# A change to a kernel

A Trainium2 kernel in raw Bass. Each change is traced through the code before it is run; then its result is given, and at the end why.

## The inputs

From the reference program:

~~~python
D_MODEL = 1024
BATCH = 1
SEQ = 512
DEPTH = 1
DEC_BATCH = 8
DEC_SEQ = 4
PAST_LEN = 4096
PAGE_SIZE = 128
GLA_HEADS = 4
GLA_DV = D_MODEL // (2 * GLA_HEADS)
GLA_DK = GLA_DV // 2
GLA_RANK = 16
GLA_TAU = 16.0
GLA_CHUNK = 64
GLA_WIDTH = GLA_HEADS * GLA_DV
NSA_HEADS = 8
NSA_KV_HEADS = 2
NSA_GROUP = NSA_HEADS // NSA_KV_HEADS
NSA_HEAD_DIM = D_MODEL // (2 * NSA_HEADS)
NSA_WIDTH = NSA_HEADS * NSA_HEAD_DIM
CMP_BLK = 32
CMP_STRIDE = 16
CMP_HIDDEN = 2 * NSA_HEAD_DIM
SLC_BLK = 64
SLC_TOP_N = 16
WINDOW = 512
NSA_QBLK = 64
FORCE_BONUS = 1e4
NEG = -1e30
MIX_WIDTH = GLA_WIDTH + NSA_WIDTH
D_FF = -(-8 * D_MODEL // (3 * 256)) * 256
ALPHA = (2 * DEPTH) ** 0.25
BETA = (8 * DEPTH) ** -0.25
KV_W = 2 * NSA_KV_HEADS * NSA_HEAD_DIM
IN_SIZES = (GLA_HEADS * GLA_DK, GLA_HEADS * GLA_DK, GLA_WIDTH, GLA_RANK, GLA_WIDTH,
            NSA_WIDTH, KV_W, KV_W, KV_W, 3 * NSA_HEADS)
IN_WIDTH = sum(IN_SIZES)
IN_SPLITS = tuple(int(v) for v in np.cumsum(IN_SIZES)[:-1])
~~~

The reference program's inputs, by name, type and shape:

~~~text
x_prompt: float32 [1, 512, 1024]
x_sample: float32 [8, 4, 1024]
state_gla: float32 [1, 8, 4, 64, 128]
cache_cmp_kv: float32 [1, 320, 128, 2, 2, 64]
cache_slc_kv: float32 [1, 320, 128, 2, 2, 64]
cache_win_kv: float32 [1, 8, 512, 2, 2, 64]
page_table: int32 [8, 32]
c_prompt: float32 [1, 1024]
c_sample: float32 [8, 1024]
ln_in_g: float32 [1024]
ln_in_b: float32 [1024]
w_ada: float32 [1, 1024, 6144]
b_ada: float32 [1, 6144]
w_in: float32 [1, 1024, 2856]
gla_w_a2: float32 [1, 16, 256]
gla_b_a: float32 [1, 256]
gla_norm_g: float32 [1, 128]
cmp_pe: float32 [1, 32, 2, 64]
cmp_w1: float32 [1, 2, 2048, 128]
cmp_b1: float32 [1, 2, 128]
cmp_w2: float32 [1, 2, 128, 64]
w_o: float32 [1, 1024, 1024]
ln1_g: float32 [1, 1024]
ln1_b: float32 [1, 1024]
w_ffn_in: float32 [1, 1024, 5632]
w_ffn_out: float32 [1, 2816, 1024]
ln2_g: float32 [1, 1024]
ln2_b: float32 [1, 1024]
~~~

## The kernel

This version passes the check below. Parts that the changes do not touch are left out, as marked.

~~~python
from contextlib import ExitStack
import concourse.bass as bass
from concourse import mybir
ALU = mybir.AluOpType
ACT = mybir.ActivationFunctionType
F32 = mybir.dt.float32
I32 = mybir.dt.int32
U32 = mybir.dt.uint32
AX = mybir.AxisListType
P = 128
D = 1024
KD = D // P
LP = 512
TT = LP // P
DB, DS = 8, 4
LS = DB * DS
NT = LP + LS
# ... lines 18 to 22 left out
GH, DK, DV = 4, 64, 128
RANK, TAU = 16, 16.0
CH = 32
NCH = LP // CH
NH, G, R, HD = 8, 2, 4, 64
ROWS = G * R * DS
KVW = 2 * G * HD
# ... lines 30 to 32 left out
SPAN = PAST // P
SEG = 16
NSEG = PAST // SEG
NCS = NSEG - 1
NSEGP = LP // SEG
NCP = NSEGP - 1
HID = 128
JP = SEG // 2
NB = PAST // 64 + 1
NEG = -1e30
GELU_A, GELU_C = 0.7978845608028654, 0.044715
ZQG, ZKG, ZVG, ZRG, ZQN, ZKV = 0, 2, 4, 8, 12, 16
ZT = 22
MISC = RANK + 3 * NH
C_WIN, C_XW, C_XS, C_SLC, C_CMP = 0, WIN, WIN + DS, WIN + 2 * DS, WIN + 2 * DS + PAST
C_ALL = C_CMP + NCS + 1
NPT = 4 + SPAN + 2 + 2
# ... lines 50 to 59 left out
def build(nc, a, out):
    (y_t, gla_p, gla_s, cmp_p, cmp_s, slc_p, slc_s, win_p, win_s) = out
    gate_scr = nc.dram_tensor("gate_scr", (LS, R, G, 3), F32, kind="Internal").ap()
    with ExitStack() as ctx:
# ... lines 64 to 66 left out
        def sem(name):
            if name not in sems:
                sems[name] = ctx.enter_context(nc.semaphore(name))
            return sems[name]
        RX = sb("trunk", [P, KD * NT])
        RM = sb("mixreg", [P, KD * NT])
        RZ = sb("zreg", [P, ZT * NT])
        W1 = sb("w1", [P, 2, 2, JP, HID])
        RR = sb("ringreg", [P, RING * SLOT])
        RC = sb("creg", [P, SPAN * KVW])
        RS = sb("sreg", [P, SPAN * KVW + 4 * KVW])
        X = RX[:, :].rearrange("p (k t) -> p k t", k=KD)
        XC = RM[:, :].rearrange("p (k t) -> p k t", k=KD)
        MIXT = XC
        U = RC[:, 0:KD * NT].rearrange("p (k t) -> p k t", k=KD)
        SQ = RS[:, 0:KD * NT].rearrange("p (k t) -> p k t", k=KD)
        Z = RZ[:, :].rearrange("p (k t) -> p k t", k=ZT)
# ... lines 84 to 88 left out
        ident = sb("ident", [P, P])
# ... lines 90 to 97 left out
        w2 = sb("w2", [P, 2, HD])
        pe_t = sb("pe_t", [P, 2, 2, JP])
        cb1 = sb("cb1", [P, 2])
        cbias = sb("cbias", [P, 2])
        wa2 = sb("wa2", [RANK, GH * DK])
        ba = sb("ba", [P, 2])
        gng = sb("gng", [P, 1])
# ... lines 105 to 128 left out
        PS = ctx.enter_context(nc.psum_tensor("PS", [P, 8, 512], F32))
# ... lines 130 to 135 left out
        ada_rows = [RS[0:NC, 4352 + b * 2 * P:4352 + (b + 1) * 2 * P] for b in range(2)]
        VW = DV * GH + 3 * KVW
        VT = RS[:, 0:(TT + 1) * VW].rearrange("p (t c) -> p t c", t=TT + 1)
        S1 = RS[:, (TT + 1) * VW:(TT + 1) * VW + (NCH + 1) * P].rearrange("p (c v) -> p c v", c=NCH + 1)
        GW = 2 * NT
        LA, BC, DM, DL = (RR[:, i * GW:(i + 1) * GW].rearrange("p (h t) -> p h t", h=2) for i in range(4))
        ATT = RR[:, 2 * GW:2 * GW + 16 * P].rearrange("p (h t i) -> p h t i", h=GH, t=TT)
        SQG = RR[:, 0:GH * NT].rearrange("p (h t) -> p h t", h=GH)
        S0 = RR[:, 4 * GW:4 * GW + 2 * DB * P].rearrange("p (h b v) -> p h b v", h=2, b=DB)
        KE = RR[:, 6400:6400 + (TT + 1) * 256].rearrange("p (t c) -> p t c", t=TT + 1)
        ATTS = RR[0:LS, 7680:7680 + GH * LS].rearrange("p (h i) -> p h i", h=GH)
        E = [RC[:, i * GW:(i + 1) * GW].rearrange("p (h t) -> p h t", h=2) for i in range(4)]
        TH = RC[:, 0:GH * NT].rearrange("p (h t) -> p h t", h=GH)
        S0P = RC[:, 4 * GW:4 * GW + (NCH + 1) * P].rearrange("p (c v) -> p c v", c=NCH + 1)
        SST = [S0P, S1]
        VMB = RC[0:LS, 6528:6528 + DB * P].rearrange("p (b v) -> p b v", b=DB)
        rmask = RC[:, 7552:7552 + NT]
# ... lines 153 to 166 stand in the diff
        qcur = RR[:, 5120:5120 + 2 * LP].rearrange("p (r t) -> p r t", r=2)
        pst = RR[:, 6144:6144 + 2 * 8].rearrange("p (b k j) -> p b k j", b=2, k=4)
        gpc = RR[:, 6160:6160 + 2 * TT * 6].rearrange("p (r t c) -> p r t c", r=2, t=TT)
        PCW = R * TT * NCP
        pc = RR[:, 6208:6208 + G * PCW]
        pcst = RR[:, 7200:7200 + 3 * G * R * TT].rearrange("p (k j) -> p k j", k=3)
        CB = RC[:, :].rearrange("p (e s c x) -> p e s c x", e=2, s=SEG, c=2)
        SBF = RS[:, 0:SPAN * KVW]
        SBV = SBF.rearrange("p (t c x) -> p t c x", t=SPAN, c=2)
        WBF = RS[:, SPAN * KVW:SPAN * KVW + 4 * KVW]
        WBV = WBF.rearrange("p (t c x) -> p t c x", t=4, c=2)
        XTS = RR[:, :].rearrange("p (u g n) -> p u g n", u=16, g=G)
        KT = RZ[:, 0:SPAN * P]
        KTW = RZ[:, 4096:4096 + WIN]
        PSC = RZ[0:ROWS, 4608:4608 + C_ALL]
        PTS = RZ[:, 4608 + C_ALL:4608 + C_ALL + NPT * ROWS].rearrange("p (n r) -> p n r", r=ROWS)
        o_ = 4608 + C_ALL + NPT * ROWS
        kcT = RZ[:, o_:o_ + NSEG]
        vc = sb("vc", [P, 2, P])
        hgx = RZ[:, o_ + NSEG:o_ + NSEG + 2 * NCS]
        osb = RZ[0:ROWS, o_ + NSEG + 2 * NCS:o_ + NSEG + 2 * NCS + P]
        assert o_ + NSEG + 2 * NCS + P <= ZT * NT
        HXS = sb("hxs", [P, 2 * NCS])
        def seg_src(u, h, g):
            return PS[g * HD:(g + 1) * HD, u % 2, h * 2 * P:(h + 1) * 2 * P].rearrange("p (e n) -> p e n", e=2)
        def seg_dst(u, h, g):
            return XTS[h * HD:(h + 1) * HD, u, g, :].rearrange("p (n e) -> p e n", e=2)
        def matmul(o, lhsT, rhs, start, stop, **kw):
            return nc.tensor.matmul(o, lhsT, rhs, start=start, stop=stop, **kw)
        block = ctx.enter_context(nc.Block())
        @block.sync
        def _(sp):
# ... lines 199 to 231 left out
            sp.wait_ge(sem("rows_ready"), 3 * (TT + 1))
            for o, c in ((cmp_p, 512), (slc_p, 768), (win_p, 1024)):
                sp.dma_start(o.rearrange("(t p) c -> p t c", p=P), VT[:, 0:TT, c:c + KVW]).then_inc(sem("kv_out"), 16)
            for o, c in ((cmp_s, 512), (slc_s, 768)):
                sp.dma_start(o, VT[0:LS, TT, c:c + KVW]).then_inc(sem("kv_out"), 16)
# ... lines 237 to 243 left out
            for g in range(G):
# ... lines 245 to 247 left out
            sp.wait_ge(sem("gla_scan"), 2 * NCH)
            for h in range(2):
                sp.dma_start(gla_p[2 * h:2 * h + 2].rearrange("h k v -> (h k) v"),
                             SST[h][:, NCH, :]).then_inc(sem("gla_out"), 16)
            for h in range(2):
                sp.wait_ge(sem("gla_snew"), h + 1)
# ... lines 254 to 266 stand in the diff
                else:
                    sp.wait_ge(sem("zs"), 6)
                sp.dma_start(WBF, a["win"][bass.ds(b, 1)].rearrange("o (p t) c -> p (o t c)", p=P)).then_inc(sem("win_in"), 16)
                sp.dma_start(VX[:, 0, :], win_s[bass.ds(b, 1), WIN - DS:WIN, P:KVW].rearrange("o q c -> (o q) c")).then_inc(sem("win_in"), 16)
                sp.dma_start(VX[:, 1, :], slc_s.rearrange("(b q) c -> b q c", q=DS)[bass.ds(b, 1), :, P:KVW].rearrange("o q c -> (o q) c")).then_inc(sem("win_in"), 16)
# ... lines 272 to 284 left out
        def _(pool):
# ... lines 286 to 290 left out
            fill(ident[:, :], 0.0)
# ... lines 292 to 335 left out
            nc.gpsimd.memset(rmask[:, 0:LP].rearrange("p (c i) -> p c i", i=CH)[:, :, 0:1], 0.0).then_inc(sem("rmask"), 1)
            pool.wait_ge(sem("rmask"), 1)
# ... lines 338 to 351 stand in the diff
                    pool.wait_ge(sem("seg_t"), 16 * b)
                    pool.wait_ge(sem("slc_in"), 16 * b)
                nc.gpsimd.indirect_dma_start(out=RC[:, :], out_offset=None, in_=a["cmp"],
# ... lines 355 to 365 left out
        def _(pe):
# ... lines 367 to 412 left out
            def in_turn(i, first, last_turn):
                for k in range(RING):
                    n = S_IN + 2 * k
                    slot_ready_in_turn(n, i)
                    if last_turn and k == RING - 1:
                        pe.wait_ge(sem("dense_free"), ZT + 1)
                        wm = ring[n % RING][:, 0:KD * MISC].rearrange("p (k c) -> p k c", k=KD)
                        project(lambda c: wm[:, c, :], 0, U, MISC).then_inc(sem("weights_used"), 2)
                    else:
                        for f in range(2):
                            pe.wait_ge(sem("dense_free"), i * 8 + 2 * k + f + 1)
                            project(lambda c: wslot[n % RING][:, c, f * P:(f + 1) * P], f, U).then_inc(sem("weights_used"), 1)
                    slot_ready_in_turn(n + 1, i)
                    if k:
                        pe.wait_ge(sem("ada_row"), i * 4 + N_ADA1 + k)
                        if k == 1:
                            pe.wait_ge(sem("mod_free"), i + 3)
# ... lines 430 to 438 left out
            pe.wait_ge(sem("dense_free"), ZT + 1 + 2)
            pe.wait_ge(sem("mod_free"), 6)
            src = [ZVG + i for i in range(4)] + [ZKV + i for i in range(6)]
            for t in range(TT + 1):
                n = P if t < TT else LS
                cols = slice(t * P, t * P + n)
                if t >= 2:
                    pe.wait_ge(sem("rows_ready"), 3 * (t - 1))
                bank = 4 * (t % 2)
                for q, z in enumerate(src):
                    last = nc.tensor.transpose(PS[0:n, bank + q // 4, (q % 4) * P:(q % 4 + 1) * P], Z[:, z, cols], ident[:, :])
                    if q == 3 or q == 7:
                        last.then_inc(sem("rows_t"), 1)
                nc.tensor.transpose(PS[0:n, bank + 2, 256:256 + MISC], zM[:, cols], ident[0:MISC, 0:MISC]).then_inc(sem("rows_t"), 1)
            pe.wait_ge(sem("rows_ready"), 3 * (TT + 1))
            pe.wait_ge(sem("w1_in"), 16)
            for c in range(2):
                for n in range(2 * JP):
                    last = matmul(PS[:, 6, c:c + 1], W1[:, c, n // JP, n % JP, :], pe_t[:, c, n // JP, n % JP:n % JP + 1],
                                  n == 0, n == 2 * JP - 1)
            last.then_inc(sem("pe_bias"), 1)
            for h in range(2):
# ... lines 461 to 466 stand in the diff
                for t in range(TT):
                    for c in range(4):
                        cols = slice(t * P + c * CH, t * P + (c + 1) * CH)
                        matmul(PS[c * CH:(c + 1) * CH, h % 2, (hp * TT + t) * CH:(hp * TT + t + 1) * CH],
                               E[1][lo:lo + DK, hp, cols], E[0][lo:lo + DK, hp, cols], True, True)
# ... lines 472 to 477 stand in the diff
                    last = nc.tensor.transpose(PS[0:n, 4 + t // 2, ((t % 2) * 2 + h) * P:((t % 2) * 2 + h + 1) * P],
# ... lines 479 to 484 stand in the diff
                for c in range(4):
                    for t in range(TT):
# ... lines 487 to 492 left out
            pe.wait_ge(sem("gla_scan"), 2 * NCH)
            pe.wait_ge(sem("s0_in"), 16)
            for h in range(GH):
                hp, lo = h // 2, (h % 2) * DK
                matmul(PS[:, 4 + h % 2, h * LS:(h + 1) * LS], VT[0:LS, TT, h * DV:(h + 1) * DV], ATTS[:, h, :], True, False, skip_group_check=True)
                for b in range(DB):
                    c = slice(LP + b * DS, LP + (b + 1) * DS)
# ... lines 500 to 506 stand in the diff
                    for c in range(4):
# ... lines 508 to 514 stand in the diff
                for s in range(2):
# ... lines 516 to 530 stand in the diff
                    last = nc.tensor.transpose(PS[:, u % 2, n * P:(n + 1) * P], CB[:, n % 2, 2 * j + n // 2, c, :], ident[:, :])
                last.then_inc(sem("seg_t"), 1)
            def compress(b, u, xt, n):
                c, j = u // JP, u % JP
                for m in range(2):
# ... lines 536 to 568 stand in the diff
                        n = (r * TT + j) * NCP
                        last = matmul(PS[:, g, n:n + NCP], Z[g * HD:(g + 1) * HD, ZQN + r, j * P:(j + 1) * P],
                                      kcTp[g * HD:(g + 1) * HD, :], True, True)
            last.then_inc(sem("nsa_cs"), 1)
            pe.wait_ge(sem("nsa_cp"), 1)
            for h in range(G * R):
                for j in range(TT):
                    n = (h * TT + j) * NCP
                    last = nc.tensor.transpose(PS[0:NCP, h, j * P:(j + 1) * P], pc[:, n:n + NCP], ident[:, :])
                last.then_inc(sem("nsa_ct"), 1)
            def scores(i, t):
                j, g = t // 2 % TT, t % 2
                lo, w = g * HD, (j + 1) * P
                q = qcur[lo:lo + HD, t // 8, j * P:(j + 1) * P]
                if t >= 2:
                    pe.wait_ge(sem("nsa_exp"), i * 32 + 2 * (t - 1))
                matmul(PS[:, 2 * g, 0:w], q, Z[lo:lo + HD, ZKV + 2, 0:w], True, True)
                matmul(PS[:, 2 * g + 1, 0:w], q, Z[lo:lo + HD, ZKV + 4, 0:w], True, True).then_inc(sem("nsa_sc"), 1)
            def turned(i, t):
                j, pb = t // 2 % TT, PB[t % 3]
                for q in range(2):
                    pe.wait_ge(sem("nsa_p"), i * 32 + 2 * t + q + 1)
                    for k in range(j + 1):
                        last = nc.tensor.transpose(PS[:, 6 + q, k * P:(k + 1) * P],
                                                   pb[:, q * LP + k * P:q * LP + (k + 1) * P], ident[:, :])
# ... lines 594 to 605 left out
            pe.wait_ge(sem("nsa_cte"), G * R)
# ... lines 607 to 651 left out
            def turn(b):
                nc.tensor.transpose(PS[:, 7, 3 * P:3 * P + ROWS], osb, ident[0:ROWS, 0:ROWS]).then_inc(sem("o_t"), 1)
# ... lines 654 to 724 left out
            for k in range(N_O):
                slot_ready(S_O, 0, k)
                for f in range(2):
                    pe.wait_ge(sem("res_free"), 2 * k + f + 1)
                    project(lambda c: wslot[(S_O + k) % RING][:, c, f * P:(f + 1) * P], f, MIXT).then_inc(sem("weights_used"), 1)
# ... lines 730 to 769 left out
        def _(act):
            step = [0]
            def link(ins):
                step[0] += 1
                ins.then_inc(sem("act_step"), 1)
                act.wait_ge(sem("act_step"), step[0])
            def ln_act(nth, g, last=False):
# ... lines 777 to 780 left out
                nc.scalar.activation(rstd[:, :], rstd[:, :], ACT.Sqrt).then_inc(sem("ln_rstd"), 1)
                for k in range(KD):
                    act.wait_ge(sem("ln_h"), nth * KD + k + 1)
                    nc.scalar.activation(X[:, k, :], XC[:, k, :], ACT.Identity, bias=lnv[:, 2 * nth + 1, k:k + 1],
                                         scale=lnv[:, 2 * nth, k:k + 1]).then_inc(sem("ln_x"), 1)
            act.wait_ge(sem("consts_in"), 144)
            nc.scalar.activation(cth[:, :, :], cs[:, :, :], ACT.Tanh, scale=0.5).then_inc(sem("c_tanh"), 1)
            ln_act(0, 0)
            def copy_tiles(i, n):
                for t in range(n):
                    act.wait_ge(sem("weights_used"), i * 16 + 2 * (S_IN + t // 2 * 2) + t % 2 + 1)
                    nc.scalar.activation(Z[:, bass.ds(i * 8 + t, 1), :].rearrange("p o (h t) -> p (o h) t", h=2), dense[t % 2], ACT.Copy).then_inc(sem("dense_free"), 1)
# ... lines 793 to 796 left out
            nc.scalar.activation(halves(zM[:, :]), dense[0][0:MISC], ACT.Copy).then_inc(sem("dense_free"), 1)
            for t in range(TT + 1):
                n = P if t < TT else LS
                bank = 4 * (t % 2)
                for q, w in ((0, 512), (1, 512), (2, 256)):
                    act.wait_ge(sem("rows_t"), 3 * t + q + 1)
                    if q == 2:
                        nc.scalar.activation(GT[0:n, t, :], PS[0:n, bank + 2, 256:256 + MISC], ACT.Copy).then_inc(sem("gt"), 1)
                    nc.scalar.activation(VT[0:n, t, q * 512:q * 512 + w], PS[0:n, bank + q, 0:w], ACT.Copy).then_inc(sem("rows_ready"), 1)
            act.wait_ge(sem("gt"), TT + 1)
            nc.scalar.activation(GT[:, 0:TT, RANK:MISC], GT[:, 0:TT, RANK:MISC], ACT.Tanh, scale=0.5).then_inc(sem("gates_tanh"), 1)
            nc.scalar.activation(GT[0:LS, TT, RANK:MISC], GT[0:LS, TT, RANK:MISC], ACT.Tanh, scale=0.5).then_inc(sem("gates_tanh"), 1)
            for h in range(2):
                act.wait_ge(sem("decay_x"), h + 1)
                link(nc.scalar.activation(halves(DM[:, h, :]), stat[h], ACT.Abs, bias=ba[:, h:h + 1]))
            link(nc.scalar.activation(DL[:, :, :], DM[:, :, :], ACT.Exp, scale=-1.0))
            nc.scalar.activation(DM[:, :, :], DL[:, :, :], ACT.Ln, bias=1.0).then_inc(sem("decay_ln"), 1)
# ... lines 814 to 848 stand in the diff
                act.wait_ge(sem("nsa_ct"), h + 1)
                nc.scalar.activation(PCT[:, h, :], PS[0:NCP, h, :], ACT.Copy).then_inc(sem("nsa_cte"), 1)
            for r in range(R):
                act.wait_ge(sem("nsa_cv"), r + 1)
                nc.scalar.activation(MIXT[:, 4 + r, 0:LP], PS[:, r, :], ACT.Copy).then_inc(sem("nsa_co"), 1)
            def exponentials(i, t):
# ... lines 855 to 859 left out
                for q in range(2):
                    nc.scalar.activation(PB[t % 3][:, q * LP:q * LP + w], PS[:, 2 * g + q, 0:w], ACT.Exp, scale=HD ** -0.5,
                                         bias=pst[:, g, 1, q:q + 1], accum_out=pst[:, g, 2, q:q + 1]).then_inc(sem("nsa_exp"), 1)
            with act.Fori(0, R // 2) as i:
                act.wait_ge(sem("nsa_out"), i * 16 + 1)
                for h in range(2):
                    nc.scalar.activation(qcur[:, h, :], Z[:, bass.ds(i * 2 + ZQN + h, 1), 0:LP].rearrange("p o t -> p (o t)"),
                                         ACT.Copy).then_inc(sem("nsa_q"), 1)
                exponentials(i, 0)
                for t in range(16):
# ... lines 870 to 875 left out
                    for q in range(2):
                        act.wait_ge(sem("nsa_pt"), i * 32 + 2 * t + 1 + q)
                        nc.scalar.activation(pt[:, 4 * q * P:4 * q * P + w], PS[:, 6 + q, 0:w], ACT.Copy).then_inc(sem("nsa_ptev"), 1)
            def exp_part(b, q):
# ... lines 880 to 882 left out
                nc.scalar.activation(v, v, ACT.Exp, bias=smx[:, 1, 1:2], accum_out=pmx[:, 1, q:q + 1]).then_inc(sem("sc_exp"), 1)
            def seg_copy(b, u):
                act.wait_ge(sem("seg_t"), b * 16 + u + 1)
                for h in range(2):
                    nc.scalar.activation(seg_dst(u, h, 0), seg_src(u, h, 0), ACT.Copy).then_inc(sem("seg_ev"), 1)
            def batch(b, waited):
# ... lines 889 to 891 left out
                for g in range(G):
                    nc.scalar.activation(qbd[g * HD:(g + 1) * HD, g, :, :], zS[g * HD:(g + 1) * HD, 0:R, bass.ds(b * DS, DS)],
                                         ACT.Copy).then_inc(sem("batch_q"), 1)
                nc.scalar.activation(knew[:, :, :], zS[:, 4:6, bass.ds(b * DS, DS)], ACT.Copy).then_inc(sem("batch_q"), 1)
# ... lines 896 to 903 left out
                nc.scalar.activation(HXS[:, :], PS[:, 2, 0:2 * NCS], ACT.Identity, bias=cbias[:, 0:1]).then_inc(sem("cmp_hx"), 1)
# ... lines 905 to 907 left out
                nc.scalar.activation(hgx[:, :], hgx[:, :], ACT.Tanh, scale=GELU_A).then_inc(sem("cmp_tanh"), 1)
# ... lines 909 to 911 left out
                nc.scalar.activation(kcT[:, 0:NCS], PS[:, 4, 0:NCS], ACT.Copy, scale=0.5).then_inc(sem("cmp_kev"), 1)
# ... lines 913 to 918 left out
                nc.scalar.activation(HXS[:, :], PS[:, 3, 0:2 * NCS], ACT.Identity, bias=cbias[:, 1:2]).then_inc(sem("cmp_hx"), 1)
                for n in range(9):
                    act.wait_ge(sem("kt_t"), b * 9 + n + 1)
                    dst = KT[:, (n - 1) * 512:n * 512] if n else KTW
                    nc.scalar.activation(dst, PS[:, n % 2, :], ACT.Copy).then_inc(sem("kt_ev"), 1)
                act.wait_ge(sem("cmp_poly"), b * 2 + 2)
                nc.scalar.activation(hgx[:, :], hgx[:, :], ACT.Tanh, scale=GELU_A).then_inc(sem("cmp_tanh"), 1)
                act.wait_ge(sem("sc_max"), b * 3 + 2)
                v = PSC[:, C_WIN:C_WIN + WIN + DS]
                nc.scalar.activation(v, v, ACT.Exp, bias=smx[:, 1, 0:1], accum_out=smx[:, 2, 0:1]).then_inc(sem("sc_exp"), 1)
# ... lines 929 to 934 left out
            for k in range(KD):
                nc.scalar.activation(X[:, k, :], X[:, k, :], ACT.Copy, scale=ALPHA).then_inc(sem("x_alpha"), 1)
            ln_act(1, 2)
            act.wait_ge(sem("ln_u"), 2 * (KD + 1))
            for k in range(KD):
                nc.scalar.activation(X[:, k, :], X[:, k, :], ACT.Copy, scale=ALPHA).then_inc(sem("x_alpha"), 1)
            def gate(i, n):
                for k in range(n):
                    act.wait_ge(sem("weights_used"), i * 8 + 2 * S_F1 + 2 * k + 1)
                    act.wait_ge(sem("h_ready"), i * RING + k + 1)
                    nc.scalar.activation(halves(SQ[:, k % 2, :]), dense[0], ACT.Tanh, scale=0.5).then_inc(sem("gate_th"), 1)
# ... lines 946 to 951 left out
        def _(dve):
            step = [0]
            def link(ins):
                step[0] += 1
                ins.then_inc(sem("dve_step"), 1)
                dve.wait_ge(sem("dve_step"), step[0])
# ... lines 958 to 990 left out
            def mod_copy(i, t, c, bank):
                dve.wait_ge(sem("ada_t"), i * 4 + t)
                nc.vector.tensor_tensor(mod[:, bass.ds(c, 1), :, :].rearrange("p o k c -> p (o k) c"), pmods(bank),
                                        bada[:, bass.ds(c, 1), :].rearrange("p o k -> p (o k)").unsqueeze(2).to_broadcast([P, KD, NC]),
                                        ALU.add).then_inc(sem("mod_free"), 1)
            dve.sem_inc(sem("mod_free"), 1)
            dve.sem_inc(sem("dense_free"), 2)
# ... lines 998 to 1017 left out
            dve.wait_ge(sem("mod_free"), 3)
# ... lines 1019 to 1030 left out
            link(nc.vector.tensor_single_scalar(pmod[:, :], pidx[:, :], 3, op=ALU.bitwise_and))
            link(nc.vector.tensor_copy(pmodf[:, :], pmod[:, :]))
# ... lines 1033 to 1036 left out
            for q in range(DS):
                link(nc.vector.tensor_scalar(smx[:, 0, 0:1], pmodf[0:ROWS, 0:1], float(q), NEG, ALU.is_ge, ALU.mult))
                link(nc.vector.tensor_copy(wpen[:, q * P:q * P + 1], smx[:, 0, 0:1]))
                link(nc.vector.tensor_scalar(smx[:, 0, 1:2], pmodf[0:ROWS, 0:1], float(q), NEG, ALU.is_lt, ALU.mult))
                link(nc.vector.tensor_copy(wpen[:, WIN + q:WIN + q + 1], smx[:, 0, 1:2]))
                link(nc.vector.tensor_copy(wpen[:, WIN + DS + q:WIN + DS + q + 1], smx[:, 0, 1:2]))
            link(nc.vector.tensor_copy(VMB[:, :, 0:DS], bmask[:, :].unsqueeze(2).to_broadcast([LS, DB, DS])))
            link(nc.vector.tensor_tensor(smask[:, :].rearrange("p (b q) -> p b q", q=DS), smask[:, :].rearrange("p (b q) -> p b q", q=DS),
# ... lines 1045 to 1049 left out
            with dve.Fori(0, TURNS - 1) as i:
                turn_rows(i)
# ... lines 1052 to 1057 stand in the diff
            dve.wait_ge(sem("pe_bias"), 1)
            nc.vector.tensor_tensor(cbias[:, :], PS[:, 6, 0:2], cb1[:, :], ALU.add).then_inc(sem("cbias"), 1)
            dve.wait_ge(sem("decay_ln"), 1)
            for h in range(2):
                link(nc.vector.tensor_scalar(halves(LA[:, h, :]), stat[h], ba[:, h:h + 1], 0.0, ALU.add, ALU.min))
            link(nc.vector.tensor_tensor(LA[:, :, :], LA[:, :, :], DM[:, :, :], ALU.subtract))
            dve.wait_ge(sem("rmask"), 2)
            for h in range(2):
                link(nc.vector.tensor_tensor_scan(BC[:, h, :], rmask, LA[:, h, :], 0.0, ALU.mult, ALU.add))
            nc.vector.memset(S0P[:, 0, :], 0.0).then_inc(sem("gla_sums"), 1)
            nc.vector.memset(S1[:, 0, :], 0.0)
            for lo, hi, n, w in ((0, LP, NCH, CH), (LP, NT, DB, DS)):
# ... lines 1070 to 1076 left out
            dec = gdec[:, :, 0:NCH]
            decs = gdec[:, :, NCH:NCH + DB]
            nc.vector.tensor_copy(dec, E[2][:, :, CH - 1:LP:CH]).then_inc(sem("gla_dec"), 1)
            nc.vector.tensor_copy(decs, E[2][:, :, LP + DS - 1:NT:DS]).then_inc(sem("gla_dec"), 1)
            dve.wait_ge(sem("gla_dec"), 2)
            for n, z in ((0, ZQG), (1, ZKG), (2, ZQG), (3, ZKG)):
# ... lines 1083 to 1088 stand in the diff
                for c in range(4):
                    rows = slice(c * CH, (c + 1) * CH)
                    nc.vector.tensor_tensor(
                        RR[rows, 2 * GW:2 * GW + 16 * P].rearrange("p (a b t i) -> p a b t i", a=2, b=2, t=TT)[:, :, h2, :, rows],
                        PS[rows, h2, 0:256].rearrange("p (a t i) -> p a t i", a=2, t=TT),
                        gmask[rows, :].unsqueeze(1).unsqueeze(1).to_broadcast([CH, 2, TT, CH]), ALU.mult).then_inc(sem("gla_attm"), 1)
# ... lines 1095 to 1100 stand in the diff
                    nc.vector.scalar_tensor_tensor(out=SST[h][:, c + 1, :], in0=SST[h][:, c, :], scalar=dec[:, h, c:c + 1],
                                                   in1=PS[:, 4 - 4 * h + c % 4, (c // 4) * P:(c // 4 + 1) * P],
                                                   op0=ALU.mult, op1=ALU.add).then_inc(sem("gla_scan"), 1)
                    dve.wait_ge(sem("gla_scan"), h * NCH + c + 1)
            for h in range(GH):
# ... lines 1106 to 1109 left out
                if h % 2 == 1:
# ... lines 1111 to 1114 left out
                        last = nc.vector.scalar_tensor_tensor(out=S0[:, hp, b, :], in0=S0[:, hp, b, :], scalar=decs[:, hp, b:b + 1],
                                                              in1=PS[:, 6 + b // 4, (b % 4) * P:(b % 4 + 1) * P], op0=ALU.mult, op1=ALU.add)
# ... lines 1117 to 1141 stand in the diff
            tiles_ = [P, G * R * TT, NCP]
            for g in range(G):
                link(nc.vector.scalar_tensor_tensor(
                    out=pc[:, g * PCW:(g + 1) * PCW].rearrange("p (r n) -> p r n", r=R), in0=PS[:, g, 0:PCW].rearrange("p (r n) -> p r n", r=R),
                    scalar=HD ** -0.5, in1=pcp.rearrange("p t n -> p (t n)").unsqueeze(1).to_broadcast([P, R, TT * NCP]),
                    op0=ALU.mult, op1=ALU.add))
            link(nc.vector.tensor_reduce(pcst[:, 0, :], by_tile, AX.X, ALU.max))
            link(nc.vector.tensor_scalar(pcst[:, 0, :], pcst[:, 0, :], 0.9 * NEG, None, ALU.max))
            nc.vector.tensor_tensor(by_tile, by_tile, pcst[:, 0, :].unsqueeze(2).to_broadcast(tiles_), ALU.subtract).then_inc(sem("nsa_cx"), 1)
            dve.wait_ge(sem("nsa_ce"), 1)
            link(nc.vector.tensor_reduce(pcst[:, 1, :], by_tile, AX.X, ALU.add))
            link(nc.vector.tensor_scalar(pcst[:, 1, :], pcst[:, 1, :], 1e-30, None, ALU.max))
            link(nc.vector.reciprocal(pcst[:, 1, :], pcst[:, 1, :]))
            for g in range(G):
                n = slice(g * R * TT, (g + 1) * R * TT)
                gate_c = GT[:, 0:TT, RANK:MISC].rearrange("p t (r c) -> p r t c", r=R)[:, :, :, 3 * g:3 * g + 1].rearrange("p r t o -> p r (t o)")
                link(nc.vector.tensor_tensor(pcst[:, 2, n].rearrange("p (r t) -> p r t", r=R), pcst[:, 1, n].rearrange("p (r t) -> p r t", r=R),
                                             gate_c, ALU.mult))
            nc.vector.tensor_tensor(by_tile, by_tile, pcst[:, 2, :].unsqueeze(2).to_broadcast(tiles_), ALU.mult).then_inc(sem("nsa_cp"), 1)
            for h in range(1, G * R, 2):
                dve.wait_ge(sem("nsa_ct"), h + 1)
                nc.vector.tensor_copy(PCT[:, h, :], PS[0:NCP, h, :]).then_inc(sem("nsa_cte"), 1)
# ... lines 1164 to 1167 left out
            with dve.Fori(0, R // 2) as i:
# ... lines 1169 to 1171 left out
                    ins.then_inc(sem("dve_step"), 1)
                    dve.wait_ge(sem("dve_step"), i * PER + base + count[0])
                for h in range(2):
                    lk(nc.vector.tensor_copy(gpc[:, h, :, :], GT[:, 0:TT, bass.ds(i * 12 + RANK + 6 * h, 6)]))
                def prepare(t):
# ... lines 1177 to 1183 left out
                    nc.vector.tensor_scalar(st[:, 1, :], st[:, 0, :], -HD ** -0.5, None, ALU.mult).then_inc(sem("nsa_max"), 1)
# ... lines 1185 to 1195 left out
                def output(t):
# ... lines 1197 to 1199 left out
                    nc.vector.tensor_tensor(o, o, PS[g * HD:(g + 1) * HD, 4 + g, 0:P], ALU.add).then_inc(sem("nsa_out"), 1)
# ... lines 1201 to 1212 left out
            for r in range(R):
                nc.vector.tensor_scalar(zS[:, r, :], Z[:, ZQN + r, LP:NT], HD ** -0.5, None, ALU.mult).then_inc(sem("zs"), 1)
            nc.vector.tensor_copy(zS[:, 4, :], Z[:, ZKV + 4, LP:NT]).then_inc(sem("zs"), 1)
            nc.vector.tensor_copy(zS[:, 5, :], Z[:, ZKV + 2, LP:NT]).then_inc(sem("zs"), 1)
# ... lines 1217 to 1259 left out
                    ins.then_inc(sem("dve_step"), 1)
                    dve.wait_ge(sem("dve_step"), b * SPER + sbase + count[0])
# ... lines 1262 to 1351 left out
            for f in range(KD):
# ... lines 1353 to 1364 left out
                nc.vector.tensor_tensor(x[:, LP:NT], x[:, LP:NT], rstd[:, 0:LS], ALU.add).then_inc(sem("x_res"), 1)
# ... lines 1366 to 1368 left out
            dve.wait_ge(sem("mod_free"), 7)
# ... lines 1370 to 1385 left out
            with dve.Fori(0, KD // 2) as i:
                for f in range(2):
# ... lines 1388 to 1400 left out
                    nc.vector.tensor_tensor(x[:, LP:NT], x[:, LP:NT], rstd[:, 0:LS], ALU.add).then_inc(sem("x_res"), 1)
# ... lines 1402 to 1459 left out
~~~

## The check

Each version is built for the chip and then run in the instruction-level simulator with its race detector on. The run must end, and the outputs must be finite and agree with the reference within bounds. A version can fail by a data race, a semaphore race, a deadlock, NaN or inf, wrong values, a read of memory that it has not written, or a refusal by the build. The simulator fills memory that was never written with NaN and refuses most reads of bytes that still belong to an earlier tile. The race detector takes semaphore waits and drains, with what follows from them, as order. Queue order serves between TensorE's matmuls and transposes, except in the row-tile case below; on another engine it does not order a compute instruction's write after an earlier compute instruction's read, whatever the distance. It also counts as data races, when nothing orders them, two engines on one PSUM bank and 32-partition quadrant, reads included; two matmuls from different row tiles of one tiling mode into one bank and quadrant; and two Pool instructions in which different Q7 cores both read or both write the same 16 partitions, the cores being counted from each operand's start partition. A wait on an engine's compute instruction covers its earlier compute instructions. Most reads of SBUF or PSUM bytes last written under another tensor's name are refused, padding included.

## Change 1, to the kernel above

~~~diff
--- before.py
+++ after.py
@@ -153,14 +153,13 @@
         gmask = sb("gmask", [P, CH])
         smask = sb("smask", [LS, LS])
         bmask = sb("bmask", [LS, DB])
-        CP = RC[0:NSEGP, 0:SEG * KVW]
-        CPV = CP.rearrange("p (c g j x) -> p c g j x", c=2, g=G, j=JP)
-        XTP = RZ[:, 0:16 * 64].rearrange("p (u g n) -> p u g n", u=16, g=G)
-        HX = RZ[:, 1024:1024 + 62 * 2].rearrange("p (c g n) -> p c g n", c=2, g=G)
-        HG = RZ[:, 1152:1152 + 62 * 2].rearrange("p (c g n) -> p c g n", c=2, g=G)
-        kcTp = RZ[:, 1280:1280 + NCP]
-        vcp = RZ[0:NCP, 1312:1312 + P]
-        pcp = RZ[:, 1440:1440 + TT * NCP].rearrange("p (t n) -> p t n", t=TT)
+        XTP = RM[:, 4 * NT:4 * NT + 16 * 64].rearrange("p (u g n) -> p u g n", u=16, g=G)
+        HX = RM[:, 4 * NT + 1024:4 * NT + 1024 + 62 * 2].rearrange("p (c g n) -> p c g n", c=2, g=G)
+        HG = RM[:, 4 * NT + 1152:4 * NT + 1152 + 62 * 2].rearrange("p (c g n) -> p c g n", c=2, g=G)
+        o_ = (TT + 1) * VW + (NCH + 1) * P
+        kcTp = RS[:, o_:o_ + NCP]
+        vcp = RS[0:NCP, o_ + 32:o_ + 32 + P]
+        pcp = RS[:, o_ + 160:o_ + 160 + TT * NCP].rearrange("p (t n) -> p t n", t=TT)
         PCT = RZ[0:NCP, 2048:2048 + G * R * LP].rearrange("p (h t) -> p h t", h=G * R)
         PB = [RR[:, b * 1024:(b + 1) * 1024] for b in range(3)]
         PTB = [RR[:, 3072 + b * 1024:3072 + (b + 1) * 1024] for b in range(2)]
@@ -254,13 +253,7 @@
                 sp.dma_start(gla_s[:, 2 * h:2 * h + 2].rearrange("b h k v -> (h k) b v"),
                              S0[:, h]).then_inc(sem("gla_out"), 16)
             sp.wait_ge(sem("kv_out"), 16 * (5 + DB))
-            sp.wait_ge(sem("gla_done"), GH)
             sp.wait_ge(sem("gla_out"), 64)
-            for c in range(2):
-                for g in range(G):
-                    o = (c * G + g) * HD
-                    sp.dma_start(CP[:, o * SEG:(o + HD) * SEG].rearrange("p (s d) -> p s d", s=SEG),
-                                 cmp_p.rearrange("(n s) x -> n s x", s=SEG)[:, :, o:o + HD]).then_inc(sem("segp_in"), 16)
             def batch(b, waited):
                 if waited:
                     sp.wait_ge(sem("pv_done"), b)
@@ -338,14 +331,14 @@
             nc.gpsimd.memset(rmask[:, LP:NT].rearrange("p (c i) -> p c i", i=DS)[:, :, 0:1], 0.0).then_inc(sem("rmask"), 1)
             pool.wait_ge(sem("ln_mean"), 1)
             pool.dma_start(W1[:], a["w1"]).then_inc(sem("w1_in"), 16)
-            pool.wait_ge(sem("gla_done"), GH)
-            pool.wait_ge(sem("gla_out"), 64)
+            pool.wait_ge(sem("mod_free"), 6)
             nc.gpsimd.memset(pcp, 0.0).then_inc(sem("pcp0"), 1)
             pool.wait_ge(sem("pcp0"), 1)
             nc.gpsimd.affine_select(out=pcp, in_=pcp, compare_op=ALU.is_ge, fill=NEG, base=-(2 * SEG - 1),
                                     pattern=[[P, TT], [-SEG, NCP]], channel_multiplier=1).then_inc(sem("pcp"), 1)
             pool.wait_ge(sem("pcp"), 1)
-            pool.wait_ge(sem("segp_t"), 16)
+            pool.wait_ge(sem("gla_done"), GH)
+            pool.wait_ge(sem("gla_out"), 64)
             pool.wait_ge(sem("idx"), 1)
             for b in range(DB):
                 if b:
@@ -461,6 +454,15 @@
                 for n in range(2):
                     last = matmul(stat[h][:, n, :], wa2[:, h * P:(h + 1) * P], zM[0:RANK, n * HALF:(n + 1) * HALF], True, True)
                 last.then_inc(sem("decay_x"), 1)
+            pe.wait_ge(sem("xtp"), 8)
+            pe.wait_ge(sem("rows_ready"), 3 * (TT + 1))
+            for u in range(16):
+                c, j = u // JP, u % JP
+                for m in range(2):
+                    last = matmul(PS[:, 4 + c, 0:2 * NCP].rearrange("p (g n) -> p g n", g=2), W1[:, c, m, j, :],
+                                  XTP[:, u, :, m:m + NCP], j == 0 and m == 0, j == JP - 1 and m == 1)
+                if j == JP - 1:
+                    last.then_inc(sem("cmpp_mm"), 1)
             pe.wait_ge(sem("gla_q"), 4)
             for h in range(GH):
                 hp, lo = h // 2, (h % 2) * DK
@@ -472,6 +474,13 @@
                 last = matmul(PS[0:LS, h % 2, 256 + hp * LS:256 + (hp + 1) * LS],
                               E[1][lo:lo + DK, hp, LP:NT], E[0][lo:lo + DK, hp, LP:NT], True, True)
             last.then_inc(sem("gla_att"), 1)
+            pe.wait_ge(sem("cmpp_g"), 2)
+            pe.wait_ge(sem("cbias"), 1)
+            for g in range(G):
+                last = matmul(PS[g * HD:(g + 1) * HD, 7, 0:NCP], w2[:, 0, :], HG[:, 0, g, :], True, True)
+            for g in range(G):
+                last = matmul(PS[0:NCP, 7, P + g * HD:P + (g + 1) * HD], HG[:, 1, g, :], w2[:, 1, :], True, True)
+            last.then_inc(sem("cmpp_kv"), 1)
             for h in range(2):
                 for t in range(TT + 1):
                     n = P if t < TT else LS
@@ -479,6 +488,7 @@
                                                E[3][:, h, t * P:t * P + n], ident[:, :])
             last.then_inc(sem("gla_ket"), 1)
             pe.wait_ge(sem("gla_ke"), 3)
+            pe.wait_ge(sem("cmpp_ev"), 2)
             for hp in range(2):
                 if hp == 1:
                     pe.wait_ge(sem("gla_attm"), 10)
@@ -500,7 +510,7 @@
                     last = matmul(PS[:, 4 + h % 2, h * LS + b * DS:h * LS + (b + 1) * DS], S0[lo:lo + DK, hp, b, :],
                                   E[2][lo:lo + DK, hp, c], False, b == DB - 1, skip_group_check=True)
             last.then_inc(sem("gla_os"), 1)
-            for h in range(GH):
+            def prompt_out(h):
                 hp, lo = h // 2, (h % 2) * DK
                 for t in range(TT):
                     matmul(PS[:, h, t * P:(t + 1) * P], VT[:, t, h * DV:(h + 1) * DV], ATT[:, h, t, :], True, False, skip_group_check=True)
@@ -508,7 +518,7 @@
                         cc = slice(t * P + c * CH, t * P + (c + 1) * CH)
                         last = matmul(PS[:, h, cc], SST[hp][lo:lo + DK, t * 4 + c, :], E[2][lo:lo + DK, hp, cc], False, c == 3, skip_group_check=True)
                 last.then_inc(sem("gla_o"), 1)
-            for h in range(GH):
+            def state_update(h):
                 pe.wait_ge(sem("gla_vm"), h + 1)
                 if h == 2:
                     pe.wait_ge(sem("gla_snew"), 1)
@@ -516,15 +526,24 @@
                     last = matmul(PS[(h % 2) * DK:(h % 2 + 1) * DK, 6 + s, :], KE[0:LS, TT, h * DK:(h + 1) * DK],
                                   VMB[:, 4 * s:4 * s + 4, :], True, True)
                 last.then_inc(sem("gla_us"), 1)
-            for h in range(GH):
+            def mean_square(h):
                 pe.wait_ge(sem("gla_sq"), h + 1)
-                if h == 0:
+                if h == 1:
                     pe.wait_ge(sem("gla_snew"), 2)
                 if h >= 2:
                     pe.wait_ge(sem("gla_ms_used"), h - 1)
                 for n in range(2):
                     last = matmul(dense[h % 2][:, n, :], ones[:, :], SQG[:, h, n * HALF:(n + 1) * HALF], True, True)
                 last.then_inc(sem("gla_ms"), 1)
+            state_update(0)
+            state_update(1)
+            prompt_out(0)
+            state_update(2)
+            state_update(3)
+            for h in range(1, GH):
+                prompt_out(h)
+                mean_square(h - 1)
+            mean_square(GH - 1)
             def segments(u):
                 c, j = u // JP, u % JP
                 for n in range(4):
@@ -536,33 +555,6 @@
                     last = matmul(PS[:, 2 + c, 0:2 * n].rearrange("p (g n) -> p g n", g=2), W1[:, c, m, j, :],
                                   xt[:, u, :, m:m + n], j == 0 and m == 0, j == JP - 1 and m == 1)
                 last.then_inc(sem("cmp_mm"), 1)
-            pe.wait_ge(sem("segp_in"), 64)
-            pe.wait_ge(sem("gla_done"), GH)
-            for u in range(18):
-                if u < 16:
-                    if u >= 2:
-                        pe.wait_ge(sem("segp_ev"), u - 1)
-                    c, j = u // JP, u % JP
-                    for g in range(G):
-                        last = nc.tensor.transpose(PS[:, u % 2, g * NSEGP:(g + 1) * NSEGP], CPV[:, c, g, j, :],
-                                                   ident[0:NSEGP, 0:NSEGP])
-                    last.then_inc(sem("segp_t"), 1)
-                if u >= 2:
-                    v = u - 2
-                    c, j = v // JP, v % JP
-                    pe.wait_ge(sem("segp_ev"), v + 1)
-                    for m in range(2):
-                        last = matmul(PS[:, 2 + c, 0:2 * NCP].rearrange("p (g n) -> p g n", g=2), W1[:, c, m, j, :],
-                                      XTP[:, v, :, m:m + NCP], j == 0 and m == 0, j == JP - 1 and m == 1)
-                    last.then_inc(sem("cmpp_mm"), 1)
-            pe.wait_ge(sem("cmpp_g"), 2)
-            for g in range(G):
-                last = matmul(PS[g * HD:(g + 1) * HD, 4, 0:NCP], w2[:, 0, :], HG[:, 0, g, :], True, True)
-            last.then_inc(sem("cmpp_kv"), 1)
-            for g in range(G):
-                last = matmul(PS[0:NCP, 5, g * HD:(g + 1) * HD], HG[:, 1, g, :], w2[:, 1, :], True, True)
-            last.then_inc(sem("cmpp_kv"), 1)
-            pe.wait_ge(sem("cmpp_ev"), 2)
             for g in range(G):
                 for r in range(R):
                     for j in range(TT):
@@ -814,35 +806,32 @@
             act.wait_ge(sem("gla_sums"), 5)
             for n, (src, s) in enumerate(((DM, 1.0), (DM, -1.0), (BC, 1.0), (DL, 1.0))):
                 nc.scalar.activation(E[n][:, :, :], src[:, :, :], ACT.Exp, scale=s / TAU).then_inc(sem("gla_exp"), 1)
+            act.wait_ge(sem("cbias"), 1)
+            for c in range(2):
+                act.wait_ge(sem("cmpp_mm"), c + 1)
+                nc.scalar.activation(HX[:, c, :, :].rearrange("p g n -> p (g n)"), PS[:, 4 + c, 0:2 * NCP], ACT.Identity,
+                                     bias=cbias[:, c:c + 1]).then_inc(sem("cmpp_hx"), 1)
+            act.wait_ge(sem("cmpp_poly"), 1)
+            nc.scalar.activation(HG, HG, ACT.Tanh, scale=GELU_A).then_inc(sem("cmpp_tanh"), 1)
             act.wait_ge(sem("gla_ket"), 1)
             for q in range(2):
                 nc.scalar.activation(KE[:, 2 * q:2 * q + 2, :].rearrange("p t c -> p (t c)"), PS[:, 4 + q, :], ACT.Copy).then_inc(sem("gla_ke"), 1)
             nc.scalar.activation(KE[0:LS, TT, :], PS[0:LS, 6, 0:256], ACT.Copy).then_inc(sem("gla_ke"), 1)
+            act.wait_ge(sem("gla_att"), 1)
+            nc.scalar.activation(TH, Z[:, ZRG:ZRG + GH, :], ACT.Tanh, scale=0.5).then_inc(sem("gla_th"), 1)
             act.wait_ge(sem("gla_os"), 1)
             for h in range(GH):
                 nc.scalar.activation(MIXT[:, h, LP:NT], PS[:, 4 + h % 2, h * LS:(h + 1) * LS], ACT.Copy).then_inc(sem("gla_cp"), 1)
-            act.wait_ge(sem("gla_q"), 4)
             for h in range(GH):
                 act.wait_ge(sem("gla_o"), h + 1)
                 nc.scalar.activation(MIXT[:, h, 0:LP], PS[:, h, :], ACT.Copy).then_inc(sem("gla_cp"), 1)
-            act.wait_ge(sem("gla_cp"), 2 * GH)
-            act.wait_ge(sem("gla_o"), GH)
-            for h in range(GH):
+                act.wait_ge(sem("gla_cp"), GH + h + 1)
                 nc.scalar.activation(SQG[:, h, :], MIXT[:, h, :], ACT.Square).then_inc(sem("gla_sq"), 1)
-            nc.scalar.activation(TH, Z[:, ZRG:ZRG + GH, :], ACT.Tanh, scale=0.5).then_inc(sem("gla_th"), 1)
-            for h in range(GH):
-                act.wait_ge(sem("gla_rec"), h + 1)
-                nc.scalar.activation(SQG[:, h, :], SQG[:, h, :], ACT.Sqrt).then_inc(sem("gla_rstd"), 1)
-            for u in range(16):
-                act.wait_ge(sem("segp_t"), u + 1)
-                nc.scalar.activation(XTP[:, u, :, :].rearrange("p g n -> p (g n)"), PS[:, u % 2, 0:2 * NSEGP], ACT.Copy).then_inc(sem("segp_ev"), 1)
-            act.wait_ge(sem("cbias"), 1)
-            for c in range(2):
-                act.wait_ge(sem("cmpp_mm"), 8 * (c + 1))
-                nc.scalar.activation(HX[:, c, :, :].rearrange("p g n -> p (g n)"), PS[:, 2 + c, 0:2 * NCP], ACT.Identity,
-                                     bias=cbias[:, c:c + 1]).then_inc(sem("cmpp_hx"), 1)
-            act.wait_ge(sem("cmpp_poly"), 1)
-            nc.scalar.activation(HG, HG, ACT.Tanh, scale=GELU_A).then_inc(sem("cmpp_tanh"), 1)
+                if h >= 1:
+                    act.wait_ge(sem("gla_rec"), h)
+                    nc.scalar.activation(SQG[:, h - 1, :], SQG[:, h - 1, :], ACT.Sqrt).then_inc(sem("gla_rstd"), 1)
+            act.wait_ge(sem("gla_rec"), GH)
+            nc.scalar.activation(SQG[:, GH - 1, :], SQG[:, GH - 1, :], ACT.Sqrt).then_inc(sem("gla_rstd"), 1)
             act.wait_ge(sem("nsa_cx"), 1)
             nc.scalar.activation(pc, pc, ACT.Exp).then_inc(sem("nsa_ce"), 1)
             for h in range(0, G * R, 2):
@@ -1052,6 +1041,13 @@
             turn_rows(TURNS - 1)
             dve.wait_ge(sem("mod_free"), 6)
             link(nc.vector.tensor_scalar(mod[:, 4, :, :], mod[:, 4, :, :], 1.0, None, ALU.add))
+            dve.wait_ge(sem("dense_free"), ZT + 3)
+            for c in range(2):
+                for h in range(2):
+                    for g in range(G):
+                        nc.vector.tensor_copy(XTP[h * HD:(h + 1) * HD, c * JP:(c + 1) * JP, g, :],
+                                              Z[g * HD:(g + 1) * HD, ZKV + c, 0:LP].rearrange("p (n j h) -> p h j n", j=JP, h=2)[:, h]
+                                              ).then_inc(sem("xtp"), 1)
             dve.wait_ge(sem("gates_tanh"), 2)
             link(nc.vector.tensor_scalar(GT[:, 0:TT, RANK:MISC], GT[:, 0:TT, RANK:MISC], 0.5, 0.5, ALU.mult, ALU.add))
             nc.vector.tensor_scalar(GT[0:LS, TT, RANK:MISC], GT[0:LS, TT, RANK:MISC], 0.5, 0.5, ALU.mult, ALU.add).then_inc(sem("gates_ready"), 1)
@@ -1083,6 +1079,13 @@
                 nc.vector.scalar_tensor_tensor(out=E[n][:, :, :], in0=E[n][:, :, :], scalar=DK ** -0.5 if z == ZQG else 1.0,
                                                in1=Z[:, z:z + 2, :], op0=ALU.mult, op1=ALU.mult).then_inc(sem("gla_q"), 1)
             nc.vector.memset(ATT, 0.0).then_inc(sem("att_zero"), 1)
+            dve.wait_ge(sem("cmpp_hx"), 2)
+            link(nc.vector.tensor_tensor(HG, HX, HX, ALU.mult))
+            link(nc.vector.tensor_scalar(HG, HG, GELU_C, 1.0, ALU.mult, ALU.add))
+            nc.vector.tensor_tensor(HG, HG, HX, ALU.mult).then_inc(sem("cmpp_poly"), 1)
+            dve.wait_ge(sem("cmpp_tanh"), 1)
+            nc.vector.scalar_tensor_tensor(out=HG.rearrange("p c g n -> p (c g n)"), in0=HG.rearrange("p c g n -> p (c g n)"), scalar=1.0,
+                                           in1=HX.rearrange("p c g n -> p (c g n)"), op0=ALU.add, op1=ALU.mult).then_inc(sem("cmpp_g"), 2)
             dve.wait_ge(sem("gla_att"), 1)
             dve.wait_ge(sem("att_zero"), 1)
             for h2 in range(2):
@@ -1095,6 +1098,9 @@
                 nc.vector.tensor_tensor(ATTS.rearrange("p (a b) i -> p a b i", b=2)[:, :, h2, :],
                                         PS[0:LS, h2, 256:256 + 2 * LS].rearrange("p (a i) -> p a i", a=2),
                                         smask[:, :].unsqueeze(1).to_broadcast([LS, 2, LS]), ALU.mult).then_inc(sem("gla_attm"), 1)
+            dve.wait_ge(sem("cmpp_kv"), 1)
+            nc.vector.tensor_scalar(kcTp, PS[:, 7, 0:NCP], 0.5, None, ALU.mult).then_inc(sem("cmpp_ev"), 1)
+            nc.vector.tensor_scalar(vcp, PS[0:NCP, 7, P:2 * P], 0.5, None, ALU.mult).then_inc(sem("cmpp_ev"), 1)
             for h in range(2):
                 dve.wait_ge(sem("gla_u"), h + 1)
                 for c in range(NCH):
@@ -1117,25 +1123,18 @@
                     last.then_inc(sem("gla_snew"), 1)
             dve.wait_ge(sem("gla_th"), 1)
             link(nc.vector.scalar_tensor_tensor(out=TH, in0=TH, scalar=1.0, in1=Z[:, ZRG:ZRG + GH, :], op0=ALU.add, op1=ALU.mult))
+            def scale_output(h):
+                dve.wait_ge(sem("gla_rstd"), h + 1)
+                link(nc.vector.scalar_tensor_tensor(out=MIXT[:, h, :], in0=MIXT[:, h, :], scalar=gng[:, 0:1], in1=SQG[:, h, :], op0=ALU.mult, op1=ALU.mult))
+                nc.vector.scalar_tensor_tensor(out=MIXT[:, h, :], in0=MIXT[:, h, :], scalar=0.5, in1=TH[:, h, :], op0=ALU.mult, op1=ALU.mult).then_inc(sem("gla_done"), 1)
             for h in range(GH):
                 dve.wait_ge(sem("gla_ms"), h + 1)
                 nc.vector.tensor_scalar(halves(SQG[:, h, :]), dense[h % 2], float(D // DV), 1e-6, ALU.mult, ALU.add).then_inc(sem("gla_ms_used"), 1)
                 dve.wait_ge(sem("gla_ms_used"), h + 1)
                 nc.vector.reciprocal(SQG[:, h, :], SQG[:, h, :]).then_inc(sem("gla_rec"), 1)
-            for h in range(GH):
-                dve.wait_ge(sem("gla_rstd"), h + 1)
-                link(nc.vector.scalar_tensor_tensor(out=MIXT[:, h, :], in0=MIXT[:, h, :], scalar=gng[:, 0:1], in1=SQG[:, h, :], op0=ALU.mult, op1=ALU.mult))
-                nc.vector.scalar_tensor_tensor(out=MIXT[:, h, :], in0=MIXT[:, h, :], scalar=0.5, in1=TH[:, h, :], op0=ALU.mult, op1=ALU.mult).then_inc(sem("gla_done"), 1)
-            dve.wait_ge(sem("cmpp_hx"), 2)
-            link(nc.vector.tensor_tensor(HG, HX, HX, ALU.mult))
-            link(nc.vector.tensor_scalar(HG, HG, GELU_C, 1.0, ALU.mult, ALU.add))
-            nc.vector.tensor_tensor(HG, HG, HX, ALU.mult).then_inc(sem("cmpp_poly"), 1)
-            dve.wait_ge(sem("cmpp_tanh"), 1)
-            nc.vector.scalar_tensor_tensor(out=HG.rearrange("p c g n -> p (c g n)"), in0=HG.rearrange("p c g n -> p (c g n)"), scalar=1.0,
-                                           in1=HX.rearrange("p c g n -> p (c g n)"), op0=ALU.add, op1=ALU.mult).then_inc(sem("cmpp_g"), 2)
-            dve.wait_ge(sem("cmpp_kv"), 2)
-            nc.vector.tensor_scalar(kcTp, PS[:, 4, 0:NCP], 0.5, None, ALU.mult).then_inc(sem("cmpp_ev"), 1)
-            nc.vector.tensor_scalar(vcp, PS[0:NCP, 5, 0:P], 0.5, None, ALU.mult).then_inc(sem("cmpp_ev"), 1)
+                if h >= 1:
+                    scale_output(h - 1)
+            scale_output(GH - 1)
             dve.wait_ge(sem("pcp"), 1)
             dve.wait_ge(sem("nsa_cs"), 1)
             by_tile = pc.rearrange("p (c n) -> p c n", n=NCP)
~~~

### Trace

**Step 1. Hunks in order.**
- Views: the `CP` view is dropped. `XTP`, `HX`, `HG` move from RZ to RM. `kcTp`, `vcp`, `pcp` move from RZ to RS at `o_`.
- SP: the `gla_done` wait and the four `segp_in` loads go.
- Pool: `pcp` is built after `mod_free` 6. The waits on `gla_done` and `gla_out` 64 move behind it, and the `segp_t` wait goes.
- PE: the compression matmuls (banks 4, 5) run before `gla_q`. The `cmpp_kv` matmuls (bank 7) follow `gla_att`. A `cmpp_ev` wait precedes the `gla_u` work. `prompt_out`, `state_update` and `mean_square` are interleaved. The old segment block goes.
- ACT: HX and Tanh(HG) run early, TH runs after `gla_att`, and Square and Sqrt are interleaved with the copies.
- DVE: eight `XTP` copies, an early polynomial, an early `cmpp_ev`, and `scale_output` interleaved.

**Step 2. Bounds of the new views.** NT=544, so RM has 4352 columns. XTP is 2176..3200, HX 3200..3324, HG 3328..3452. VW = 512+768 = 1280, so VT is 0..6400 of RS. S1 adds 17*128 = 2176, so `o_` = 8576. kcTp is 8576..8607, vcp 8608..8736, pcp 8736..8860, against 9216 in RS. All fit and none overlaps S1, SQ (0..4352) or `ada_rows` (4352..4864).

**Step 3. Does XTP hold the same values?** The input is token n*16+2j+h of tile ZKV+c, partitions g*64+d. The output is partition h*64+d at [c*8+j, g, n]. Both sides are [64, 8, 32]. This matches the old transpose, where x = (s within pair, d). The source is complete at `dense_free` ZT+3 = 25: the initial 2, 22 tiles and zM. Those ACT increments follow ACT's `ln_x` reads of XC, so the overwrite of RM is ordered too.

**Step 4. Early compression in PSUM.** The matmuls use banks 4 and 5 after `rows_ready` 15. The placement of `stat` is left out. The pe_bias result in bank 6 is read by DVE with no wait before the `stat` writes, which points to `stat` outside bank 6. Each group is contiguous with start on its first matmul. ACT reads them after `cmpp_mm` 1 and 2. The ket transposes reuse 4 and 5 only after `cmpp_g` 2, which DVE raises after `cmpp_tanh`, later than both HX reads on ACT. These are ordered.

**Step 5. Bank 7.** The key and value outputs use K=128 and disjoint columns, each a single non-accumulating matmul, so clearing bits costs no data. DVE evacuates them before `cmpp_ev` 2, for which PE waits before `gla_u` touches bank 7. ket uses 4..6, and `cbias` is awaited. No conflict.

**Step 6. Is there a circular wait?** DVE waits for `cmpp_hx` 2, then ACT for `cmpp_mm` 2, then PE for `xtp` 8, which DVE already gave. PE's `gla_att` needs `gla_q` 4, given before the polynomial. ACT's Tanh precedes its `gla_ket` wait, and PE reaches ket after `cmpp_g` and `cbias`. In the tail, the first trip is `prompt_out(0)` giving `gla_sq` 1. PE then does `prompt_out(1)` and `mean_square(0)`, DVE gives `gla_rec` 1, and ACT, after `gla_sq` 2, gives `gla_rstd` 1. The middle trip is ACT h=2 waiting for `gla_rec` 2, which needs `mean_square(1)`, which needs `gla_sq` 2, already given. The last is `gla_rec` 4 after `mean_square(3)`, then `scale_output(3)`. No cycle appears in the printed lines.

**Step 7. TH.** TH covers RC 0..2176, that is E[0] and E[1]. Their last PE readers are the score matmuls, and `act.wait_ge(sem("gla_att"), 1)` covers them.

**Step 8. mean_square banks.** The definition of `dense` is left out. The `gla_snew` 2 wait moves from h=0 to h=1, which suits `dense[0]` in 4, 5 and `dense[1]` in 6, 7. If so, `gla_sq` 1 follows all four `gla_cp` reads of 4 and 5. This is not provable from print.

**Step 9. Which orders went with the removed blocks?** The old chain ran from SP's `gla_out` 64 wait to the `segp_in` loads, then PE's `segp_in` wait, and on to `cmpp_mm`, `cmpp_kv` and DVE. Old Pool also waited for `gla_out` 64 before `pcp`, and DVE waits for `pcp`. So everything DVE did after `pcp` came after the gla_s stores had landed. Now Pool gives `pcp` after `mod_free` 6 alone. What relied on that chain?

**Step 10. S0 against pc.** GW = 1088, so S0 = RR[4352 : 4352+2048] = 4352..6400. PCW = 4*4*31 = 496, so pc = RR[6208 : 7200]. They overlap in 6208..6400, which is part of S0[:,1] for b=6 and all of b=7 (6272..6400).

The reader is `sp.dma_start(gla_s[:, 2 * h:2 * h + 2]..., S0[:, h]).then_inc(sem("gla_out"), 16)` for h=1, issued after `gla_snew` 2. The writer is DVE's `scalar_tensor_tensor(out=pc[:, g * PCW:...])` for g=0, columns 6208..6704, covering the whole overlap.

**Step 11. Does anything still order them?** The DMA can start only after `gla_snew` 2, so what can help in this kernel is a later wait on `gla_out`, or a chain from one.
- DVE after `gla_snew`: `gla_th`, `gla_ms`, `gla_ms_used`, `gla_rstd`, links, `pcp`, `nsa_cs`.
- PE up to `nsa_cs`: `gla_vm`, `gla_snew`, `gla_sq`, `gla_ms_used`. These lines stand whole in the diff.
- ACT before `nsa_cx`: `gla_os`, `gla_o`, `gla_cp`, `gla_rec`.
- Pool's `gla_out` wait now follows its `pcp` increment.

Only SP and later Pool wait for `gla_out`. The DMA page of the Trainium skill says that the ordering an author has is the full completion semaphore. DVE has no path to it, so the store's read and the pc write are unordered.

**Step 12. Remaining places.** The PE `gla_done` wait removed before `nsa_cs` is replaced by `gla_sq` 4, which covers ACT's reads of banks 0 and 1. WBF overwrites kcTp and pcp only after `zs` 6, later than their DVE and PE reads. Pool's slc load over VT formerly inherited `kv_out` through `segp_t`. Its own waits are left out, so that stays open.

**Step 13. Weighing.** The gla_s store for h=1 against the pc write is certain by clocks, since no printed engine path carries `gla_out` to DVE. The values may well come out right in time, but the race detector goes by waits. The possible `kv_out` and `dense` hazards rank below and are the same kind. The forecast is a data race in RR columns 6208..6400.

Verdict before the run: it fails with a data race (chance of passing: 6 in 100).

### Result

The version failed with a data race.

~~~text
RaceCondition: Single-core race (core 0)
WRITE(ringreg) without proper synchronization with prior op READ(ringreg) that updates gla_out to 64, but this WRITE only waited on gla_out >= 0. The prior op is SDMA packets on HWDGE queue of SP (qSPDynamicHW) engines 0,1,2,3,4,5,6,7,8,9,10,11,12,13,14,15 (#60 on engine 0).
Prior Instruction I-196 :  SP DMACopy wait:S[gla_snew]>=2 out=[dt.float32@out_2_dram_set+16384:[[128, 128], [32768, 8], [1, 128]]] in=[dt.float32@ringreg_set+5376:[[8192, 128], [128, 8], [1, 128]]] queue=qSPDynamicHW mode=Copy oob_is_err=True cce_op=AluOpType.bypass single_packet=False ant_dge_precooked=True  update:S[gla_out]+=16
Current Instruction I-4751 : DVE TensorScalarPtr wait:S[nsa_cs]>=1 out=[dt.float32@ringreg_set+6208:[[8192, 128], [1, 496]]] in=[dt.float32@PS_set:[[4096, 128], [1, 496]], 0.125, dt.float32@sreg_set+8736:[[9216, 128], [0, 4], [1, 124]]] op0=AluOpType.mult reverse0=False op1=AluOpType.add reverse1=False apply_transpose=False is_tensor_scalar_addr=False is_scalar_tensor_tensor=True is_tensor_tensor_scan=False negate_second_output=False  update:S[dve_step]++1
~~~

## Trying a fix

Step 10 found this fault. The message's READ I-196 is the `S0[:, h]` store of h=1 from ringreg column 5376, raising `gla_out` to 64; its WRITE I-4751 is the g=0 `pc` write at 6208, 496 columns wide, with `gla_out` waited for only to 0. DVE must wait for 64 itself. The removed chain also carried `kv_out` to Pool, restored beside it.

~~~diff
--- before.py
+++ after.py
@@ -340,4 +340,5 @@
             pool.wait_ge(sem("gla_done"), GH)
             pool.wait_ge(sem("gla_out"), 64)
+            pool.wait_ge(sem("kv_out"), 16 * (5 + DB))
             pool.wait_ge(sem("idx"), 1)
             for b in range(DB):
@@ -1136,4 +1137,5 @@
                     scale_output(h - 1)
             scale_output(GH - 1)
+            dve.wait_ge(sem("gla_out"), 64)
             dve.wait_ge(sem("pcp"), 1)
             dve.wait_ge(sem("nsa_cs"), 1)
~~~

The full count of 64 orders all four GLA stores before `pc`, and through `nsa_cx` before ACT's later `qcur` writes at 5120. The stores need nothing DVE does after this wait, so no cycle forms. Pool's `kv_out` wait repeats what the old `segp_in` chain implied, so it adds none either. What remains is a second race hidden in left-out lines, likely around `dense` or the first slc load; that risk is moderate. Chance of passing: 80 in 100.

The patched version passed the check.

The run confirms that the patch cures the race; it was not run on a chip. "DVE must wait for 64 itself" is too strong: Pool's `gla_out` wait, put back before `pcp`, would also carry the order. Pool's `kv_out` wait guards a load in left-out lines; its need is unproven.

## Why change 1 failed

The deciding rule is the DMA page of the Trainium skill: only the full completion count shows a DMA finished.

Before the change, two paths protected the bytes that `S0` and `pc` share. Pool waited for `gla_out` 64 before building `pcp`, which DVE awaits. SP waited for it before the `segp_in` loads, which fed PE, `cmpp_kv` and DVE.

On a chip a late store could send `pc` values to `gla_s`. The DVE work in between makes this improbable, but nothing forbids it (not run).

The trace in hindsight. The forecast was right, by the right cause. Steps 9, 10 and 11 decide the case, and they hold. Steps 4 and 8 rested on the unprinted placement of `stat` and `dense`. The patched version keeps those lines and passes, and its DVE wait comes after the `mean_square` matmuls, so the simulator finds no race there without its help. The `kv_out` doubt of step 12 is different: the patched version adds a Pool wait for it, so its pass does not show whether the left-out waits of the slc load were already enough.

To carry over. When a change deletes a load or moves a wait on a store's completion semaphore, list every later writer of the bytes that store reads. Check that each still reaches the full count by some chain of waits, even if it was formerly inherited through an unrelated mask or load.
